# Modulated layer: normalised mixing branches, output projection and squared-ReLU feed-forward

A Trainium2 kernel in Tile, and a series of changes to it. Each change is traced through the code, then its result is given.

The kernel keeps activations as eight 128-partition blocks: `HL` holds high and low parts for the matmuls and `big` the fp32 values. `mm3` multiplies split operands in three TensorE passes, and it advances a Python `clock` by which `pump` traces suspended generator tasks, such as norms and residuals, between matmuls. Most weights stream through tag "r", are split into tag "t" ahead of use by `want` or `hlsplit`, and smaller tiles come from tags "h" and "y"; eight PSUM banks rotate under tag "b". Most of the feed-forward part runs as seven-product block multiplications in `FF1` and `FF2`, traced from one sorted event list. Data dependences are ordered by generated semaphores, while `tc.issue_after` adds queue order for `behind()` and for the copies in `hlsplit`.

## The inputs

The reference program's inputs, by name, type and shape:

~~~text
x: float32 [1, 1024, 1024]
c: float32 [1, 1024]
w_ada: float32 [1, 1024, 6144]
b_ada: float32 [1, 6144]
g_pre_mix: float32 [1, 1024]
g_post_mix: float32 [1, 1024]
w_in: float32 [1, 1024, 1792]
gm_ln_g: float32 [1, 256]
gm_ln_b: float32 [1, 256]
gm_w_s: float32 [1, 4, 128, 128]
gm_b_s: float32 [1, 4, 128]
rg_conv_w: float32 [1, 4, 512]
rg_conv_b: float32 [1, 512]
rg_w_a: float32 [1, 2, 8, 64, 64]
rg_b_a: float32 [1, 2, 8, 64]
rg_w_x: float32 [1, 2, 8, 64, 64]
rg_b_x: float32 [1, 2, 8, 64]
rg_lam: float32 [1, 2, 8, 64]
ft_w: float32 [1, 4, 64, 64]
ft_b: float32 [1, 4, 64]
g_mix_out: float32 [1, 1024]
w_out: float32 [1, 1024, 1024]
g_pre_ff: float32 [1, 1024]
g_post_ff: float32 [1, 1024]
w_ff1: float32 [1, 1024, 4096]
w_ff2: float32 [1, 4096, 1024]
~~~

## The kernel

This version passes the check below. Parts that the changes do not touch are left out, as marked.

~~~python
from contextlib import nullcontext
import concourse.bass as bass
import concourse.tile as tile
from concourse import mybir
from concourse._compat import with_exitstack
F32 = mybir.dt.float32
F32R = mybir.dt.float32r
AF = mybir.ActivationFunctionType
ALU = mybir.AluOpType
PSUM = bass.MemoryType.PSUM
MUL, ADD, SUB = ALU.mult, ALU.add, ALU.subtract
D = 1024
S = 1024
DFF = 4096
NK = 8
EPS = 1e-6
HALF = ((0, 512), (512, 1024))
PV = {}
_n = 0
for _name, _w in (("b_ada", 48), ("g_pre_mix", 8), ("g_post_mix", 8), ("g_pre_ff", 8), ("g_post_ff", 8),
                  ("g_mix_out", 8), ("conv_w", 16), ("conv_b", 4), ("b_a", 8), ("b_x", 8), ("lam", 8),
                  ("ft_b", 2), ("ln_g", 2), ("ln_b", 2)):
    PV[_name] = (_n, _w)
    _n += _w
NPV = _n
@with_exitstack
def trunk(ctx, tc, xT, c, pv, ident, w_ada, w_k, w_in, w_v, gates, k1, k2, k3, gmft, w_out, w_ff1, w_ff2, out):
    nc = tc.nc
    const = ctx.enter_context(tc.tile_pool(name="const", bufs=1))
    pool = ctx.enter_context(tc.tile_pool(name="pool", bufs=20))
    psum = ctx.enter_context(tc.tile_pool(name="psum", bufs=8, space=PSUM))
    dram = ctx.enter_context(tc.tile_pool(name="dram", bufs=1, space=bass.MemoryType.DRAM))
    V, A, G, T = nc.vector, nc.scalar, nc.gpsimd, nc.tensor
    def tt(name, dt=F32, n=1024):
        return pool.tile([128, n], dt, tag="t", name=name)
    def th(name, dt=F32, n=512):
        return pool.tile([128, n], dt, tag="h", name=name, bufs=7)
    def pb(name="pb"):
        return psum.tile([128, 512], F32, tag="b", name=name)
    def pa(name="pa"):
        return [pb(name), pb(name)]
    def act2(out, ps, func, **kw):
        for h, (a, b) in enumerate(HALF):
            A.activation(out=out[:, a:b], in_=ps[h], func=func, **kw)
    def ctile(name, n, dt=F32, bufs=1):
        return const.tile([128, n], dt, name=name, tag=name, bufs=bufs)
    pvt = ctile("pvt", NPV)
    idt = ctile("idt", 128)
    ones = ctile("ones", 128)
    eps = ctile("eps", 1)
    mod = ctile("mod", 48)
    ab = ctile("ab", 56)
    sp = ctile("sp", 64)
    HL = const.tile([128, 8, 2, 1024], F32R, name="HL", tag="HL")
    big = const.tile([128, 8, 1024], F32, name="big", tag="big")
    x1d = dram.tile([8, 128, 1024], F32, name="x1d", tag="x1d")
    a1, b1, a2, b2, g1, g2, bp1 = (ab[:, i * 8:i * 8 + 8] for i in range(7))
    def col(name, i, n=1):
        a = PV[name][0] + i
        return pvt[:, a:a + n]
    clock = [0.0]
    tasks = []
    busy = [False]
    class Task:
        def __init__(self, gen, delay):
            self.gen, self.at, self.done = gen, clock[0] + delay, False
            tasks.append(self)
        def step(self):
            busy[0] = True
            try:
                self.at = clock[0] + (next(self.gen) or 0.0)
            except StopIteration:
                self.done = True
                tasks.remove(self)
            busy[0] = False
    def spawn(gen, delay=0.0):
        return Task(gen, delay)
    def pump():
        if busy[0]:
            return
        n = 0
        while n < 64:
            due = [t for t in tasks if t.at <= clock[0]]
            if not due:
                return
            min(due, key=lambda t: t.at).step()
            n += 1
    def join(*ts):
        for t in ts:
            while not t.done:
                t.step()
    pe = [None]
    def behind():
        return tc.issue_after(pe[0]) if pe[0] is not None else nullcontext()
    def mm(o, w, x, start, stop, more=False):
        pe[0] = T.matmul(o, w, x, start=start, stop=stop, skip_group_check=more).ins
        n = 1
        for d in o.shape[1:]:
            n *= d
        clock[0] += n / 2400.0 * (4 if w.dtype == F32 else 1)
    def mm3(outs, wh, wl, xs, start, stop, more=False):
        n = len(outs)
        for i in range(n):
            mm(outs[i], wh, xs[i][0], start, False, more)
        for i in range(n):
            mm(outs[i], wh, xs[i][1], False, False, more)
        for i in range(n):
            mm(outs[i], wl, xs[i][0], False, stop, more)
        pump()
    def load(src, n=1024, name="raw", tag="r"):
        r = pool.tile([128, n], F32, tag=tag, name=name, bufs={"r": 4}.get(tag))
        nc.sync.dma_start(out=r, in_=src)
        return r
    def split(src, n=1024, hi=None, lo=None, eng=None):
        hi = tt("hi", F32R, n) if hi is None else hi
        lo = tt("lo", F32R, n) if lo is None else lo
        A.copy(hi, src)
        (eng or V).tensor_tensor(out=lo, in0=src, in1=hi, op=SUB)
        return hi, lo
    wlist = []
    for m in (0, 1, 4, 5):
        wlist.append((("in", m), w_in[m], G))
    for i in range(2):
        wlist.append((("v", i), w_v[i], G))
    for m in (6, 7):
        wlist.append((("in", m), w_in[m], G))
    KO = (6, 7, 0, 1, 2, 3, 4, 5)
    for k in KO:
        wlist.append((("out", k), w_out[k], G))
    for f in range(4):
        wlist.append((("1", f), w_ff1[f], V))
    for b in (0, 1):
        for f in (2 * b, 2 * b + 1):
            wlist.append((("2", f), w_ff2[f], V))
    for f in (30, 31):
        wlist.append((("2", f), w_ff2[f], V))
    windex = {key: i for i, (key, _, _) in enumerate(wlist)}
    wtile, wpos = {}, [0]
    def prep_to(i):
        while wpos[0] <= min(i, len(wlist) - 1):
            key, src, eng = wlist[wpos[0]]
            wtile[key] = split(load(src, tag="r"), eng=eng)
            wpos[0] += 1
    def want(key, ahead=2):
        prep_to(windex[key] + ahead)
        return wtile[key]
    def hx(k, a, b):
        return HL[:, k, 0, a:b], HL[:, k, 1, a:b]
    def rstd(ss, n, dst, w=512):
        c = w // 128
        with behind():
            for i in range(c):
                mm(dst[:, i:i + 1], ss[:, i * 128:(i + 1) * 128], ones[:, 0:1], True, True)
        sd = ctile("sd", 8, bufs=4)
        dg = ctile("dg", 512)
        A.activation(out=sd[:, 0:c], in_=dst[:, 0:c], func=AF.Sqrt, scale=1.0 / n, bias=eps)
        V.reciprocal(sd[:, 4:4 + c], sd[:, 0:c])
        V.tensor_tensor(out=dg[:, 0:w].rearrange("p (i j) -> p i j", i=c),
                        in0=idt.unsqueeze(1).to_broadcast([128, c, 128]),
                        in1=sd[:, 4:4 + c].unsqueeze(2).to_broadcast([128, c, 128]), op=MUL)
        yield 2.6
        with behind():
            mm(dst[:, 0:w], ones, dg[:, 0:w], True, True)
    def run(gen):
        for _ in gen:
            pass
    nc.sync.dma_start(out=pvt, in_=pv)
    cond = tt("cond")
    nc.sync.dma_start(out=cond, in_=c)
    G.memset(ones, 1.0)
    G.memset(eps, EPS)
    def load_x(hh, m):
        a, b = HALF[hh]
        nc.sync.dma_start(out=big[:, m:m + 2, a:b], in_=xT[m:m + 2, :, a:b].rearrange("m p s -> p m s"))
    for m in range(0, 8, 2):
        load_x(0, m)
        if m == 0:
            nc.sync.dma_start(out=idt, in_=ident)
    sg = tt("sg")
    A.activation(out=sg, in_=cond, func=AF.Tanh, scale=0.5)
    V.tensor_scalar(out=sg, in0=sg, scalar1=1.0, scalar2=0.5, op0=ADD, op1=MUL)
    V.tensor_tensor(out=cond, in0=cond, in1=sg, op=MUL)
    def xsum(hh, m, ss, eng):
        a, b = HALF[hh]
        for k in (m, m + 1):
            if k == 0:
                A.activation(out=ss, in_=big[:, k, a:b], func=AF.Square)
                continue
            sq = th("sq")
            A.activation(out=sq, in_=big[:, k, a:b], func=AF.Square)
            eng.tensor_tensor(out=ss, in0=ss, in1=sq, op=ADD)
    wr, ar, wka, wkb = {}, {}, {}, {}
    def stage_load(k):
        wr[k] = load(w_k[k], 768, "wkr", "r")
        ar[k] = (load(w_ada[8 + k], tag="t"), load(w_ada[k], tag="t"))
    def stage_mod(k):
# ... lines 197 to 203 left out
        if k % 2 == 0:
            wka[k // 2] = tt("wka", F32R)
        wa, wb = wka[k // 2], tt("wkb", F32R)
        o = (k % 2) * 512
        split(raw[:, 0:256], 256, wa[:, o:o + 256], wa[:, o + 256:o + 512])
        split(raw[:, 256:768], 512, wb[:, 0:512], wb[:, 512:1024])
        wkb[k] = wb
        A.activation(out=r0, in_=r0, func=AF.Copy, accum_out=mod[:, k:k + 1])
        V.tensor_scalar(out=b1[:, k:k + 1], in0=mod[:, k:k + 1], scalar1=col("b_ada", k), scalar2=None, op0=ADD)
    def stage_h(k, hh, rx):
        a, b = HALF[hh]
        xk = big[:, k, a:b]
        V.scalar_tensor_tensor(out=xk, in0=xk, scalar=a1[:, k:k + 1], in1=rx[hh], op0=MUL, op1=MUL)
        A.activation(out=HL[:, k, 0, a:b], in_=xk, func=AF.Identity, bias=b1[:, k:k + 1])
        V.scalar_tensor_tensor(out=HL[:, k, 1, a:b], in0=xk, scalar=b1[:, k:k + 1], in1=HL[:, k, 0, a:b],
                               op0=ADD, op1=SUB)
    def kw(k, m):
        if m < 2:
            o = (k % 2) * 512 + m * 128
            return wka[k // 2][:, o:o + 128], wka[k // 2][:, o + 256:o + 384]
        o = (m - 2) * 128
        return wkb[k][:, o:o + 128], wkb[k][:, o + 512:o + 640]
    def stage_mm(k, hh, ps, ms):
        for m in ms:
            mm3([ps[m]], *kw(k, m), [hx(k, *HALF[hh])], k == 0, k == 7)
    rx = pa("rx")
    ss0 = th("ss")
    for m in range(0, 8, 2):
        xsum(0, m, ss0, V)
    stage_load(0)
    stage_load(1)
    V.tensor_scalar(out=bp1, in0=col("b_ada", 8, 8), scalar1=1.0, scalar2=None, op0=ADD)
    run(rstd(ss0, D, rx[0]))
    stage_mod(0)
    stage_h(0, 0, rx)
    stage_load(2)
    stage_mod(1)
    ss1 = th("ss")
    ps = [pb("zk%d" % i) for i in range(6)]
    def evac_z(m, ps, hh, eng):
        a, b = HALF[hh]
        src = ps[m]
        if eng is A:
            A.copy(big[:, 2 + m, a:b], src)
        else:
            V.tensor_copy(big[:, 2 + m, a:b], src)
    for k in range(8):
# ... lines 251 to 301 left out
    def ada(blk):
        r = load(w_ada[blk], tag="r")
        V.scalar_tensor_tensor(out=r, in0=r, scalar=1.0, in1=cond, op0=MUL, op1=MUL,
                               accum_out=mod[:, blk:blk + 1])
    def vec(dst, blk, gname, one):
        V.tensor_tensor(out=dst, in0=mod[:, blk:blk + 8], in1=col("b_ada", blk, 8), op=ADD)
        if one:
            V.tensor_scalar(out=dst, in0=dst, scalar1=1.0, scalar2=None, op0=ADD)
        if gname:
            V.tensor_tensor(out=dst, in0=dst, in1=col(gname, 0, 8), op=MUL)
    def ada_all():
        for blk in range(16, 48):
            ada(blk)
            yield 2.6
        vec(g1, 16, "g_post_mix", False)
        vec(b2, 24, None, False)
        vec(a2, 32, "g_pre_ff", True)
        vec(g2, 40, "g_post_ff", False)
    def z_mm(m, halves=(0, 1), p=None, ahead=2):
        wh, wl = want(("in", m), ahead)
        p = pa("z") if p is None else p
        for k in range(8):
            cs = slice(k * 128, k * 128 + 128)
            mm3([p[h] for h in halves], wh[:, cs], wl[:, cs],
                [hx(k, *HALF[h]) for h in halves], k == 0, k == 7)
        return p
    xr_t, xs_t = {}, {}
    def conv(t):
        z = big[:, 2 + t, :]
        xr = tt("xr")
        V.tensor_scalar(out=xr, in0=z, scalar1=col("conv_w", 8 + t), scalar2=col("conv_b", t), op0=MUL, op1=ADD)
        for k, (o0, o1, i0, i1) in ((0, (2, 1024, 0, 1022)), (1, (1, 1024, 0, 1023)), (3, (0, 1023, 1, 1024))):
            V.scalar_tensor_tensor(out=xr[:, o0:o1], in0=z[:, i0:i1], scalar=col("conv_w", k * 4 + t),
                                   in1=xr[:, o0:o1], op0=MUL, op1=ADD)
            yield 0.9
        xr_t[t] = xr
        xs_t[t] = split(xr)
    gs_t = {}
    def gate_w(t):
        gr = load(gates[t], 512, "graw")
        gs = tt("gs", F32R)
        split(gr, 512, gs[:, 0:512], gs[:, 512:1024])
        gs_t[t] = gs
# ... lines 345 to 405 left out
    def ysplit(k, hh):
        a, b = HALF[hh]
        split(big[:, k, a:b], 512, HL[:, k, 0, a:b], HL[:, k, 1, a:b])
# ... lines 409 to 425 left out
    def ft_fold(t):
        z = big[:, 6 + t, :]
        P = tt("pq")
# ... lines 429 to 432 left out
        F = tt("fo")
# ... lines 434 to 443 left out
    def ft_g():
        gt = th("ftg")
        p = pb("gp")
        for t in range(2):
            for i in range(2):
                o = (t * 2 + i) * 128
                mm(p[:, o:o + 128], kt[2][:, 514 + i * 128:642 + i * 128], gm[:, 768 + t * 128:896 + t * 128],
                   True, True)
        A.copy(gt, p)
        return gt
    def ft_a(t, F, ex, gt):
        p = pa("fa")
        for j in range(8):
            o = (t * 2 + j // 4) * 128
            mm(p[j // 4][:, (j % 4) * 128:(j % 4) * 128 + 128], F[:, j * 128:j * 128 + 128], gt[:, o:o + 128], True, True)
            pump()
        q = pb("fx")
        mm(q[:, 0:128], ex, gt[:, t * 256:t * 256 + 128], True, True)
        at, ax = tt("at"), th("ax", F32, 128)
        act2(at, p, AF.Copy)
        A.copy(ax, q[:, 0:128])
        return at, ax
# ... lines 466 to 490 left out
    def rg_all():
        for t in range(4):
            if t + 1 < 4:
                gate_w(t + 1)
                nxt = conv(t + 1)
            else:
                nxt = iter(())
            for w in rg(t):
                yield w
                next(nxt, None)
            for w in nxt:
                yield w
# ... lines 503 to 519 left out
    F = [ft_fold(t) for t in range(2)]
    for t in range(1):
        act2(big[:, t, :], z_mm(t, ahead=1), AF.Copy)
    FA = [ft_a(t, *F[t], gt) for t in range(2)]
# ... lines 524 to 546 left out
    def vchunk(n):
        return vs[n // 4][:, (n % 4) * 256:(n % 4) * 256 + 256]
# ... lines 549 to 564 left out
    def smix():
# ... lines 566 to 571 left out
        for t in range(2):
            cs = slice(t * 128, t * 128 + 128)
            V.scalar_tensor_tensor(out=tg[:, cs], in0=p[:, cs], scalar=col("ln_b", t), in1=bsb[:, cs],
                                   op0=MUL, op1=ADD)
        out = []
        for t in range(2):
            p = pa("sp")
            for n in range(8):
                for h in (2 * t, 2 * t + 1):
                    q = (h % 2) * 64
                    mm(p[n // 4][q:q + 64, (n % 4) * 128:(n % 4) * 128 + 128], vchunk(n)[:, h * 64:h * 64 + 64],
                       wsT[:, h * 128:h * 128 + 128], True, True)
                pump()
            s = tt("sg")
            for h, (a, b) in enumerate(HALF):
                V.scalar_tensor_tensor(out=s[:, a:b].rearrange("p (n q) -> p n q", n=4),
                                       in0=p[h].rearrange("p (n q) -> p n q", n=4), scalar=col("ln_g", t),
                                       in1=tg[:, t * 128:t * 128 + 128].unsqueeze(1).to_broadcast([128, 4, 128]),
                                       op0=MUL, op1=ADD)
            out.append(s)
        return out
    def gate(t, p, halves):
        a, b = HALF[halves[0]][0], HALF[halves[-1]][1]
        g = th("gg", F32, b - a)
        for h in halves:
            A.activation(out=g[:, HALF[h][0] - a:HALF[h][1] - a], in_=p[h], func=AF.Gelu_apprx_tanh)
        y = big[:, 2 + t, a:b]
        V.tensor_tensor(out=y, in0=y, in1=g, op=MUL)
    pz = [pa("z"), pa("z")]
    for t in range(2):
        z_mm(6 + t, (0,), pz[t])
        gate(2 + t, pz[t], (0,))
    join(tln)
    sgt = smix()
    for t in range(2):
        V.tensor_tensor(out=big[:, t, :], in0=big[:, t, :], in1=sgt[t], op=MUL)
    tgf.append(spawn(norm_group((0, 1), 256), 2.0))
    def norm_rg(hh):
        a, b = HALF[hh]
        s = th("gss")
        for j, k in enumerate((2, 3, 4, 5)):
            if j == 0:
                A.activation(out=s, in_=big[:, k, a:b], func=AF.Square)
            else:
                q = th("gsq")
                A.activation(out=q, in_=big[:, k, a:b], func=AF.Square)
                V.tensor_tensor(out=s, in0=s, in1=q, op=ADD)
        yield 2.6
        rp = pb("grs")
        yield from rstd(s, 512, rp)
        for k in (2, 3, 4, 5):
            yk = big[:, k, a:b]
            V.scalar_tensor_tensor(out=yk, in0=yk, scalar=col("g_mix_out", k), in1=rp, op0=MUL, op1=MUL)
            ysplit(k, hh)
    tn0 = spawn(norm_rg(0), 0.6)
    for t in range(2):
        z_mm(6 + t, (1,), pz[t])
        gate(2 + t, pz[t], (1,))
    join(*tgf)
    for k in KO[0:4]:
        ysplit(k, 0)
    for k in KO[0:4]:
        ysplit(k, 1)
    tn1 = spawn(norm_rg(1), 0.6)
    osum = {}
    def o_evac(m, hh, p):
        a, b = HALF[hh]
        A.copy(big[:, m, a:b], p)
        if m == 0:
            osum[hh] = th("os")
            A.activation(out=osum[hh], in_=p, func=AF.Square)
        else:
            q = th("oq")
            A.activation(out=q, in_=p, func=AF.Square)
            V.tensor_tensor(out=osum[hh], in0=osum[hh], in1=q, op=ADD)
    def proj(hh, outer, late):
        a, b = HALF[hh]
        n = 4 if outer else 0
        ps = [pb("op%d" % i) for i in range(n)]
        for j, k in enumerate(KO if outer else ()):
            if j == 4:
                join(*late)
            wh, wl = want(("out", k))
            for m in range(n):
                cs = slice(m * 128, m * 128 + 128)
                mm3([ps[m]], wh[:, cs], wl[:, cs], [hx(k, a, b)], j == 0, j == 7)
        for m in range(n):
            o_evac(m, hh, ps[m])
        for m in range(n, 8):
            q = pb("op")
            cs = slice(m * 128, m * 128 + 128)
            for j, k in enumerate(KO):
                wh, wl = wtile["out", k]
                mm3([q], wh[:, cs], wl[:, cs], [hx(k, a, b)], j == 0, j == 7)
            o_evac(m, hh, q)
    def load_half(src, m, hh):
        a, b = HALF[hh]
        xh = pool.tile([128, 512], F32, tag="y", name="xh", bufs=6)
        nc.sync.dma_start(out=xh, in_=src[m][:, a:b])
        return xh
    def resid(hh):
        a, b = HALF[hh]
        r1 = pb("r1")
        yield from rstd(osum[hh], D, r1)
        s = th("xs")
        for m in range(8):
            o = big[:, m, a:b]
            V.scalar_tensor_tensor(out=o, in0=o, scalar=g1[:, m:m + 1], in1=r1, op0=MUL, op1=MUL)
            V.tensor_tensor(out=o, in0=o, in1=load_half(xT, m, hh), op=ADD)
            nc.scalar.dma_start(out=x1d[m][:, a:b], in_=o)
            if m == 0:
                A.activation(out=s, in_=o, func=AF.Square)
            else:
                q = th("xq")
                A.activation(out=q, in_=o, func=AF.Square)
                V.tensor_tensor(out=s, in0=s, in1=q, op=ADD)
            yield 2.1
        yield 2.0
        r2 = pb("r2")
        yield from rstd(s, D, r2)
        for m in range(8):
            o = big[:, m, a:b]
            u = th("u2")
            V.scalar_tensor_tensor(out=u, in0=o, scalar=a2[:, m:m + 1], in1=r2, op0=MUL, op1=MUL)
            A.activation(out=HL[:, m, 0, a:b], in_=u, func=AF.Identity, bias=b2[:, m:m + 1])
            V.scalar_tensor_tensor(out=HL[:, m, 1, a:b], in0=u, scalar=b2[:, m:m + 1], in1=HL[:, m, 0, a:b],
                                   op0=ADD, op1=SUB)
            yield 1.2
    proj(0, True, (tn0,))
    join(tn1, tad)
    tr0 = spawn(resid(0), 0.5)
    proj(1, False, ())
    join(tr0)
    ft = {}
    def ff1(f, halves, ahead=2):
        wh, wl = want(("1", f), ahead)
        p = {h: pb("f1") for h in halves}
        a, b = HALF[halves[0]][0], HALF[halves[-1]][1]
        if len(halves) == 2:
            hi, lo = tt("fh", F32R), tt("fl", F32R)
            for h in halves:
                ft[f, h] = (hi[:, HALF[h][0]:HALF[h][1]], lo[:, HALF[h][0]:HALF[h][1]])
            ft[f] = (hi, lo)
        else:
            hl = tt("fhl", F32R)
            hi, lo = ft[f, halves[0]] = hl[:, 0:512], hl[:, 512:1024]
        for k in range(8):
            cs = slice(k * 128, k * 128 + 128)
            mm3([p[h] for h in halves], wh[:, cs], wl[:, cs],
                [hx(k, *HALF[h]) for h in halves], k == 0, k == 7)
        r = tt("fr", F32, b - a)
        for h in halves:
            A.activation(out=r[:, HALF[h][0] - a:HALF[h][1] - a], in_=p[h], func=AF.Relu)
        A.activation(out=hi, in_=r, func=AF.Square)
        V.tensor_tensor(out=r, in0=r, in1=r, op=MUL)
        V.tensor_tensor(out=lo, in0=r, in1=hi, op=SUB)
    def ff2(b, halves, first, ahead=2):
        fs = (2 * b, 2 * b + 1)
        ws = [want(("2", f), ahead) for f in fs]
        for m in range(8):
            p = {h: pb("f2") for h in halves}
            cs = slice(m * 128, m * 128 + 128)
            for j, f in enumerate(fs):
                mm3([p[h] for h in halves], ws[j][0][:, cs], ws[j][1][:, cs],
                    [ft[f, h] for h in halves], j == 0, j == 1)
            for h in halves:
                acc = big[:, m, HALF[h][0]:HALF[h][1]]
                if first:
                    V.tensor_copy(acc, p[h])
                else:
                    V.tensor_tensor(out=acc, in0=acc, in1=p[h], op=ADD)
    order = [None]
    def hlsplit(raw, eng, name):
        t = tt(name, F32R)
        with tc.issue_after(order[0]) if order[0] is not None else nullcontext():
            order[0] = A.copy(t[:, 0:512], raw).ins
        eng.tensor_tensor(out=t[:, 512:1024], in0=raw, in1=t[:, 0:512], op=SUB)
        return t[:, 0:512], t[:, 512:1024]
    def comb(x, y, op, eng, name):
        t = th(name)
        eng.tensor_tensor(out=t, in0=x, in1=y, op=op)
        return t
    hT = {}
    def h_comb(p):
        def raw(k, h):
            t = th("hr")
            a, b = HALF[h]
            G.tensor_tensor(out=t, in0=HL[:, k, 0, a:b], in1=HL[:, k, 1, a:b], op=ADD)
            return t
        b11, b12 = raw(p, 0), raw(p, 1)
        T1 = comb(b12, b11, SUB, V, "hT")
# ... lines 763 to 769 left out
        hT["M6", p] = hlsplit(T2, V, "hc")
        dst = HL[:, p, 0, 512:1024], HL[:, p, 1, 512:1024]
        A.copy(dst[0], T4)
        V.tensor_tensor(out=dst[1], in0=T4, in1=dst[0], op=SUB)
        hT["M4", p] = dst
        hT["M1", p] = hx(p, 0, 512)
        hT["M2", p] = hx(4 + p, 0, 512)
        hT["M3", p] = hx(4 + p, 512, 1024)
    O1 = ("M1", "M2", "M6", "M5", "M7", "M4", "M3")
    O2 = ("M2", "M1", "M4", "M5", "M7", "M3", "M6")
    class FF1:
        def __init__(self, b):
            self.b, self.S, self.W = b, {}, {}
        def load(self):
            b = self.b
            wa, wb = (load(w_ff1[f]) for f in (2 * b, 2 * b + 1))
            self.a = wa[:, 0:512], wa[:, 512:1024], wb[:, 0:512], wb[:, 512:1024]
        def prep(self, i):
            a11, a12, a21, a22 = self.a
            S, q = self.S, O1[i]
            if q == "M6":
                S[1] = comb(a21, a22, ADD, G, "S1")
                S[2] = comb(S[1], a11, SUB, G, "S2")
            raw = {"M1": lambda: a11, "M2": lambda: a12, "M4": lambda: a22, "M5": lambda: S[1],
                   "M6": lambda: S[2], "M7": lambda: comb(a11, a21, SUB, G, "S3"),
                   "M3": lambda: comb(a12, S[2], SUB, V, "S4")}[q]()
            self.W[q] = hlsplit(raw, G, "wc")
        def step(self, i):
            q = O1[i]
            if i == 0:
                self.y = [pool.tile([128, 512], F32, tag="y", name="y", bufs=6) for _ in range(4)]
            c11, c12, c21, c22 = self.y
            first = q != "M2"
            if first:
                self.p = pb("f1")
                if q == "M5":
                    self.p5 = self.p
            p = self.p
            wh, wl = self.W.pop(q)
            for k in range(4):
                cs = slice(k * 128, k * 128 + 128)
                mm3([p], wh[:, cs], wl[:, cs], [hT[q, k]], first and k == 0, k == 3, not first)
            if q == "M1":
                A.copy(c21, p)
            elif q == "M2":
                A.activation(out=c11, in_=p, func=AF.Relu)
                A.activation(out=c11, in_=c11, func=AF.Square)
            elif q == "M6":
                V.tensor_tensor(out=c21, in0=c21, in1=p, op=ADD)
            elif q == "M5":
                V.tensor_tensor(out=c12, in0=c21, in1=p, op=ADD)
            elif q == "M7":
                V.tensor_tensor(out=c21, in0=c21, in1=p, op=ADD)
                V.tensor_tensor(out=c22, in0=c21, in1=self.p5, op=ADD)
            elif q == "M4":
                V.tensor_tensor(out=c21, in0=c21, in1=p, op=SUB)
                self.act(c21)
            else:
                V.tensor_tensor(out=c12, in0=c12, in1=p, op=ADD)
                self.act(c12)
                self.act(c22)
                ya_t[self.b] = self.y
        def act(self, c):
            A.activation(out=c, in_=c, func=AF.Relu)
            A.activation(out=c, in_=c, func=AF.Square)
    class FF2:
        def __init__(self, b):
            self.b, self.S, self.W, self.X = b, {}, {}, {}
        def load(self):
            b = self.b
            ra, rb = (load(w_ff2[f]) for f in (2 * b, 2 * b + 1))
            self.a = ra[:, 0:512], rb[:, 0:512], ra[:, 512:1024], rb[:, 512:1024]
        def prep(self, i):
            a11, a12, a21, a22 = self.a
            S, q = self.S, O2[i]
            if q == "M5":
                S[1] = comb(a21, a22, ADD, G, "S1")
            if q == "M3":
                S[2] = comb(S[1], a11, SUB, G, "S2")
            raw = {"M1": lambda: a11, "M2": lambda: a12, "M4": lambda: a22, "M5": lambda: S[1],
                   "M6": lambda: S[2], "M7": lambda: comb(a11, a21, SUB, G, "S3"),
                   "M3": lambda: comb(S[2], a12, SUB, V, "S4")}[q]()
            self.W[q] = hlsplit(raw, G, "wc")
        def xprep(self, i):
            b11, b12, b21, b22 = ya_t[self.b]
            S, q = self.S, O2[i]
            if q == "M4":
                S["T1"] = comb(b12, b11, SUB, V, "T1")
                S["T2"] = comb(b22, S["T1"], SUB, V, "T2")
            raw = {"M1": lambda: b11, "M2": lambda: b21, "M3": lambda: b22, "M5": lambda: S["T1"],
                   "M6": lambda: S["T2"], "M4": lambda: comb(S["T2"], b21, SUB, V, "T4"),
                   "M7": lambda: comb(b22, b12, SUB, V, "T3")}[q]()
            self.X[q] = hlsplit(raw, V, "xc")
        def step(self, i):
            q = O2[i]
            first = q not in ("M1", "M5", "M3")
            if first:
                self.p = [pb("f2") for _ in range(4)]
            ps = self.p
            wh, wl = self.W.pop(q)
            x = self.X.pop(q)
            for m in range(4):
                cs = slice(m * 128, m * 128 + 128)
                mm3([ps[m]], wh[:, cs], wl[:, cs], [x], first, True, not first)
            for m in range(4):
                acc, op = {"M2": (big[:, 4 + m, 0:512], SUB), "M1": (big[:, m, 0:512], ADD),
                           "M4": (big[:, 4 + m, 0:512], SUB), "M5": (big[:, 4 + m, 512:1024], ADD),
                           "M7": (big[:, 4 + m, 0:512], ADD), "M3": (big[:, m, 512:1024], ADD),
                           "M6": (big[:, 4 + m, 0:512], ADD)}[q]
                V.tensor_tensor(out=acc, in0=acc, in1=ps[m], op=op)
    ya_t = {}
    def last(b, lo, hi):
        fs = (2 * b, 2 * b + 1)
        ws = [want(("2", f)) for f in fs]
        n = hi - lo
        sm = th("fs", F32, n)
        for m in range(8):
            p = pb("f3")[:, 0:n]
            cs = slice(m * 128, m * 128 + 128)
            for j, f in enumerate(fs):
                mm3([p], ws[j][0][:, cs], ws[j][1][:, cs], [(ft[f][0][:, lo:hi], ft[f][1][:, lo:hi])], j == 0, j == 1)
            acc = big[:, m, lo:hi]
            V.tensor_tensor(out=acc, in0=acc, in1=p, op=ADD)
            if m == 0:
                A.activation(out=sm, in_=acc, func=AF.Square)
            else:
                q = th("fq", F32, n)
                A.activation(out=q, in_=acc, func=AF.Square)
                V.tensor_tensor(out=sm, in0=sm, in1=q, op=ADD)
        return sm
    def finish(sm, lo, hi):
        n = hi - lo
        xin = []
        for m in range(0, 8, 2):
            xh = tt("xh", F32, 2 * n).rearrange("p (m s) -> p m s", m=2)
            nc.sync.dma_start(out=xh, in_=x1d[m:m + 2, :, lo:hi].rearrange("m p s -> p m s"))
            xin.append(xh)
        r = pb("r3")
        yield from rstd(sm, D, r, n)
        for m in range(8):
            o = big[:, m, lo:hi]
            V.scalar_tensor_tensor(out=o, in0=o, scalar=g2[:, m:m + 1], in1=r[:, 0:n], op0=MUL, op1=MUL)
            (G if m % 3 == 1 else V).tensor_tensor(out=o, in0=o, in1=xin[m // 2][:, m % 2, :], op=ADD)
            if m % 2 == 1:
                nc.sync.dma_start(out=out[m - 1:m + 1, :, lo:hi].rearrange("m p s -> p m s"),
                                  in_=big[:, m - 1:m + 1, lo:hi])
            yield 0.9
    tr1 = spawn(resid(1), 0.5)
    for f in range(4):
        ff1(f, (0,), min(2, 3 - f))
    ff2(0, (0,), True, 1)
    ff2(1, (0,), False, 0)
    join(tr1)
    def h_all():
        for p in range(4):
            h_comb(p)
            yield 4.0
    B0 = 2
    b1s = {b: FF1(b) for b in range(B0, 16)}
    b2s = {b: FF2(b) for b in range(B0, 15)}
    b1s[B0].load()
    for f in range(4):
        ff1(f, (1,))
    th_ = spawn(h_all(), 0.0)
    ff2(0, (1,), True)
    ff2(1, (1,), False)
    join(th_)
    for m in range(4):
        V.tensor_tensor(out=big[:, m, 512:1024], in0=big[:, 4 + m, 512:1024], in1=big[:, m, 512:1024], op=SUB)
        V.tensor_tensor(out=big[:, 4 + m, 512:1024], in0=big[:, 4 + m, 512:1024], in1=big[:, 4 + m, 0:512], op=SUB)
        V.tensor_tensor(out=big[:, 4 + m, 0:512], in0=big[:, 4 + m, 0:512], in1=big[:, m, 0:512], op=SUB)
    OFF, LEAD, XLEAD, LOAD = 3.0, 4.0, 3.0, 8.0
    ev = []
    for b in range(B0, 16):
        t0 = 14.0 * (b - B0)
        if b > B0:
            ev.append((t0 - LOAD, b1s[b].load, ()))
        for i in range(7):
            ev.append((t0 + 2 * i - LEAD, b1s[b].prep, (i,)))
            ev.append((t0 + 2 * i, b1s[b].step, (i,)))
        if b < 15:
            t0 += 14.0 + OFF
            ev.append((t0 - LOAD, b2s[b].load, ()))
            for i in range(7):
                ev.append((t0 + 2 * i - LEAD, b2s[b].prep, (i,)))
                ev.append((t0 + 2 * i - XLEAD, b2s[b].xprep, (i,)))
                ev.append((t0 + 2 * i, b2s[b].step, (i,)))
    for _, fn, args in sorted(ev, key=lambda e: e[0]):
        fn(*args)
    for j, f in enumerate((30, 31)):
        hi, lo = tt("fh", F32R), tt("fl", F32R)
        for h, (a, b) in enumerate(HALF):
            split(ya_t[15][2 * j + h], 512, hi[:, a:b], lo[:, a:b])
        ft[f] = (hi, lo)
    for m in range(4):
        V.tensor_tensor(out=big[:, 4 + m, 0:512], in0=big[:, 4 + m, 0:512], in1=big[:, m, 0:512], op=ADD)
    for m in range(4):
        G.tensor_tensor(out=big[:, 4 + m, 512:1024], in0=big[:, 4 + m, 512:1024], in1=big[:, 4 + m, 0:512], op=ADD)
        G.tensor_tensor(out=big[:, m, 512:1024], in0=big[:, 4 + m, 512:1024], in1=big[:, m, 512:1024], op=SUB)
    tf = None
    for lo, hi in ((0, 512), (512, 768), (768, 1024)):
        sm = last(15, lo, hi)
        if tf is not None:
            join(tf)
        tf = spawn(finish(sm, lo, hi), 0.6)
    join(tf)
def _layout(inp):
    import numpy as np
    f = lambda n: np.asarray(inp[n])
    cols = lambda v: v.reshape(-1, 128).T
    dt = f("x").dtype
    pv = np.concatenate([
        cols(f("b_ada")[0]), cols(f("g_pre_mix")[0]), cols(f("g_post_mix")[0]), cols(f("g_pre_ff")[0]),
        cols(f("g_post_ff")[0]), cols(f("g_mix_out")[0]), cols(f("rg_conv_w")[0].reshape(-1)),
        cols(f("rg_conv_b")[0]), cols(f("rg_b_a")[0].reshape(-1)), cols(f("rg_b_x")[0].reshape(-1)),
        cols(f("rg_lam")[0].reshape(-1)), cols(f("ft_b")[0].reshape(-1)), cols(f("gm_ln_g")[0]),
        cols(f("gm_ln_b")[0])], axis=1)
    w_in = f("w_in")[0]
    wi = w_in.reshape(8, 128, 14, 128).transpose(2, 1, 0, 3).reshape(14, 128, 1024)[:8]
    wv = w_in[:, 256:512].reshape(2, 4, 128, 256).transpose(0, 2, 1, 3).reshape(2, 128, 1024)
    gates = np.zeros((4, 128, 2, 2, 128), dt)
    for j, n in enumerate(("rg_w_a", "rg_w_x")):
        w = f(n)[0].reshape(2, 4, 2, 64, 64)
        for e in range(2):
            gates[:, e * 64:e * 64 + 64, :, j, e * 64:e * 64 + 64] = w[:, :, e].transpose(1, 2, 0, 3)
    gates = gates.reshape(4, 128, 512)
    ftw = np.zeros((128, 2, 128), dt)
    w = f("ft_w")[0].reshape(2, 2, 64, 64)
    for e in range(2):
        ftw[e * 64:e * 64 + 64, :, e * 64:e * 64 + 64] = w[:, e].transpose(1, 0, 2)
    bs = np.repeat(f("gm_b_s")[0].reshape(2, 2, 1, 128), 64, axis=2).reshape(2, 128, 128).transpose(1, 0, 2)
    gmft = np.concatenate([f("gm_w_s")[0].transpose(2, 0, 1).reshape(128, 512), bs.reshape(128, 256),
                           ftw.reshape(128, 256)], axis=1)
    tw = 2 * np.pi / S
    t = np.arange(128)[:, None]
    p = np.arange(257)[None, :]
    o = 2 * np.arange(256)[None, :] + 1
    c2 = np.zeros((128, 257))
    c2[0] = 1.0 - 2.0 * (np.arange(257) % 2)
    k1 = np.concatenate([np.cos(tw * (2 * p * t % S)), np.cos(tw * (2 * p * (t + 128) % S)), c2], axis=1)
    u = np.arange(64)
    ang = 2 * np.pi * (u[:, None] * u[None, :] % 64) / 64
    ch = np.zeros((128, 2, 128))
    for e in range(2):
        ch[e * 64:e * 64 + 64, 0, e * 64:e * 64 + 64] = np.cos(ang) / 256
        ch[e * 64:e * 64 + 64, 1, e * 64:e * 64 + 64] = np.sin(ang) / 256
    k2 = np.concatenate([np.sin(tw * (2 * p * t % S)), np.sin(tw * (2 * p * (t + 128) % S)), ch.reshape(128, 256)], axis=1)
    k3 = np.concatenate([np.cos(tw * (o * t % S)), np.cos(tw * (o * (t + 128) % S)),
                         np.sin(tw * (o * (t + 1) % S)), np.sin(tw * (o * (t + 129) % S))], axis=1)
    f32 = np.float32
    return {
        "xT": f("x")[0].T.reshape(8, 128, 1024),
        "c": np.broadcast_to(f("c")[0], (128, 1024)),
        "pv": pv,
        "ident": np.eye(128, dtype=f32),
        "w_ada": f("w_ada")[0].T.reshape(48, 128, 1024),
        "w_k": w_in[:, 1024:].reshape(8, 128, 768),
        "w_in": wi,
        "w_v": wv,
        "gates": gates,
        "k1": k1.astype(f32), "k2": k2.astype(f32), "k3": k3.astype(f32),
        "gmft": gmft,
        "w_out": f("w_out")[0].reshape(8, 128, 1024),
        "w_ff1": f("w_ff1")[0].reshape(8, 128, 32, 128).transpose(2, 1, 0, 3).reshape(32, 128, 1024),
        "w_ff2": f("w_ff2")[0].reshape(32, 128, 1024),
    }
def kernel(**inputs):
# ... lines 1037 to 1041 left out
    for name, a in _layout(inputs).items():
        a = np.ascontiguousarray(a)
        arrays[f"in_{name}_dram"] = a
        args.append(nc.dram_tensor(f"in_{name}_dram", a.shape, mybir.dt.from_np(a.dtype), kind="ExternalInput").ap())
    args.append(nc.dram_tensor("out_0_dram", (8, 128, 1024), F32, kind="ExternalOutput").ap())
    with tile.TileContext(nc) as tc:
        trunk(tc, *args)
    r = run_bass_kernel_spmd(nc, [arrays], core_ids=[0])
    o = r.results[0]["out_0_dram"].reshape(1024, 1024)
    return np.ascontiguousarray(o.T)[None]
~~~

## The check

Each version is built for the chip and then run in the instruction-level simulator with its race detector on. The run must end, and the outputs must be finite and agree with the reference within bounds. A version can fail by a data race (a PSUM bank conflict among them), a semaphore race, a deadlock, NaN or inf, wrong values, a read of memory that it has not written, or a refusal by the build. The simulator fills memory that was never written with NaN and refuses most reads of bytes that still belong to an earlier tile. Tile gives a tile its slot at its first write; tiles of one tag take their slots in the order in which the code first writes them, while other ready work may be reordered; a deadlock over slots is found when the kernel is built.

## Change 1, to the kernel above

~~~diff
--- before.py
+++ after.py
@@ -27,14 +27,14 @@
 def trunk(ctx, tc, xT, c, pv, ident, w_ada, w_k, w_in, w_v, gates, k1, k2, k3, gmft, w_out, w_ff1, w_ff2, out):
     nc = tc.nc
     const = ctx.enter_context(tc.tile_pool(name="const", bufs=1))
-    pool = ctx.enter_context(tc.tile_pool(name="pool", bufs=20))
+    pool = ctx.enter_context(tc.tile_pool(name="pool", bufs=19))
     psum = ctx.enter_context(tc.tile_pool(name="psum", bufs=8, space=PSUM))
     dram = ctx.enter_context(tc.tile_pool(name="dram", bufs=1, space=bass.MemoryType.DRAM))
     V, A, G, T = nc.vector, nc.scalar, nc.gpsimd, nc.tensor
     def tt(name, dt=F32, n=1024):
         return pool.tile([128, n], dt, tag="t", name=name)
     def th(name, dt=F32, n=512):
-        return pool.tile([128, n], dt, tag="h", name=name, bufs=7)
+        return pool.tile([128, n], dt, tag="h", name=name, bufs=9)
     def pb(name="pb"):
         return psum.tile([128, 512], F32, tag="b", name=name)
     def pa(name="pa"):
@@ -107,9 +107,10 @@
         for i in range(n):
             mm(outs[i], wl, xs[i][0], False, stop, more)
         pump()
+    ld = [None]
     def load(src, n=1024, name="raw", tag="r"):
         r = pool.tile([128, n], F32, tag=tag, name=name, bufs={"r": 4}.get(tag))
-        nc.sync.dma_start(out=r, in_=src)
+        ld[0] = nc.sync.dma_start(out=r, in_=src).ins
         return r
     def split(src, n=1024, hi=None, lo=None, eng=None):
         hi = tt("hi", F32R, n) if hi is None else hi
@@ -148,9 +149,11 @@
         return HL[:, k, 0, a:b], HL[:, k, 1, a:b]
     def rstd(ss, n, dst, w=512):
         c = w // 128
+        ss = ss if isinstance(ss, list) else [ss]
         with behind():
             for i in range(c):
-                mm(dst[:, i:i + 1], ss[:, i * 128:(i + 1) * 128], ones[:, 0:1], True, True)
+                for j, t in enumerate(ss):
+                    mm(dst[:, i:i + 1], t[:, i * 128:(i + 1) * 128], ones[:, 0:1], j == 0, j == len(ss) - 1)
         sd = ctile("sd", 8, bufs=4)
         dg = ctile("dg", 512)
         A.activation(out=sd[:, 0:c], in_=dst[:, 0:c], func=AF.Sqrt, scale=1.0 / n, bias=eps)
~~~

The change gives the pool default, and with it tag "t", 19 slots and tag "h" nine, records each load's DMA in `ld[0]`, and lets `rstd` sum a list of tiles. Two things are to be checked: whether the tiles of tag "t" can all get slots, in order of first write, from 19, and whether the start and stop flags in `rstd` give each column of `dst` its complete sum.

Tags "h", "r" and "y" name their own bufs, so `bufs=19` sizes "t" alone. The pool takes 76 + 18 + 16 + 12 = 122 KB, as many as 80 + 14 + 16 + 12. `proj` holds eight `w_out` pairs, 16 tiles, and by its last key `want`, looking two entries on, has split four more. The twentieth tile waits, but the matmuls that read the sixteen need only `HL`, PSUM banks and tiles already written, and `o_evac` and `resid` draw on "h" and "y". So `proj(1, False, ())` ends and returns the slots. In the event loop M5, M6 and M7 of `hT` and the pairs of `("2", 30)` and `("2", 31)` keep at most 16 slots; "wc" and "xc" tiles are written in the order in which the steps read them, at most two for a step, so the other slots empty from the oldest of these.

In `rstd` a single tile becomes a list of one: `j == 0` and `j == len(ss) - 1` are both true, so each column is one complete matmul. A longer list starts on its first tile and stops on its last. By the Trainium skill's PSUM page a start clears bits, not data, so finished columns stay. `ld[0]` is only recorded.

Verdict: it passes the check.

Result: the version passed the check.

## Change 2, on top of change 1

~~~diff
--- before.py
+++ after.py
@@ -27,14 +27,14 @@
 def trunk(ctx, tc, xT, c, pv, ident, w_ada, w_k, w_in, w_v, gates, k1, k2, k3, gmft, w_out, w_ff1, w_ff2, out):
     nc = tc.nc
     const = ctx.enter_context(tc.tile_pool(name="const", bufs=1))
-    pool = ctx.enter_context(tc.tile_pool(name="pool", bufs=19))
+    pool = ctx.enter_context(tc.tile_pool(name="pool", bufs=20))
     psum = ctx.enter_context(tc.tile_pool(name="psum", bufs=8, space=PSUM))
     dram = ctx.enter_context(tc.tile_pool(name="dram", bufs=1, space=bass.MemoryType.DRAM))
     V, A, G, T = nc.vector, nc.scalar, nc.gpsimd, nc.tensor
     def tt(name, dt=F32, n=1024):
         return pool.tile([128, n], dt, tag="t", name=name)
     def th(name, dt=F32, n=512):
-        return pool.tile([128, n], dt, tag="h", name=name, bufs=9)
+        return pool.tile([128, n], dt, tag="h", name=name, bufs=8)
     def pb(name="pb"):
         return psum.tile([128, 512], F32, tag="b", name=name)
     def pa(name="pa"):
@@ -669,7 +669,7 @@
             o_evac(m, hh, q)
     def load_half(src, m, hh):
         a, b = HALF[hh]
-        xh = pool.tile([128, 512], F32, tag="y", name="xh", bufs=6)
+        xh = pool.tile([128, 512], F32, tag="y", name="xh", bufs=5)
         nc.sync.dma_start(out=xh, in_=src[m][:, a:b])
         return xh
     def resid(hh):
@@ -800,7 +800,7 @@
         def step(self, i):
             q = O1[i]
             if i == 0:
-                self.y = [pool.tile([128, 512], F32, tag="y", name="y", bufs=6) for _ in range(4)]
+                self.y = [pool.tile([128, 512], F32, tag="y", name="y", bufs=5) for _ in range(4)]
             c11, c12, c21, c22 = self.y
             first = q != "M2"
             if first:
@@ -885,7 +885,7 @@
         fs = (2 * b, 2 * b + 1)
         ws = [want(("2", f)) for f in fs]
         n = hi - lo
-        sm = th("fs", F32, n)
+        sm = [th("fs", F32, n) for _ in range(2)]
         for m in range(8):
             p = pb("f3")[:, 0:n]
             cs = slice(m * 128, m * 128 + 128)
@@ -893,26 +893,32 @@
                 mm3([p], ws[j][0][:, cs], ws[j][1][:, cs], [(ft[f][0][:, lo:hi], ft[f][1][:, lo:hi])], j == 0, j == 1)
             acc = big[:, m, lo:hi]
             V.tensor_tensor(out=acc, in0=acc, in1=p, op=ADD)
-            if m == 0:
-                A.activation(out=sm, in_=acc, func=AF.Square)
+            if m < 2:
+                A.activation(out=sm[m], in_=acc, func=AF.Square)
             else:
                 q = th("fq", F32, n)
                 A.activation(out=q, in_=acc, func=AF.Square)
-                V.tensor_tensor(out=sm, in0=sm, in1=q, op=ADD)
+                (G if m % 2 else V).tensor_tensor(out=sm[m % 2], in0=sm[m % 2], in1=q, op=ADD)
         return sm
+    def load_x1(lo, hi):
+        n = hi - lo
+        g = 1024 // n
+        xin = []
+        for m in range(0, 8, g):
+            xh = tt("xh", F32, g * n).rearrange("p (m s) -> p m s", m=g)
+            with tc.issue_after(ld[0]):
+                nc.sync.dma_start(out=xh, in_=x1d[m:m + g, :, lo:hi].rearrange("m p s -> p m s"))
+            xin += [xh[:, i, :] for i in range(g)]
+        return xin
     def finish(sm, lo, hi):
         n = hi - lo
-        xin = []
-        for m in range(0, 8, 2):
-            xh = tt("xh", F32, 2 * n).rearrange("p (m s) -> p m s", m=2)
-            nc.sync.dma_start(out=xh, in_=x1d[m:m + 2, :, lo:hi].rearrange("m p s -> p m s"))
-            xin.append(xh)
+        xin = load_x1(lo, hi)
         r = pb("r3")
         yield from rstd(sm, D, r, n)
         for m in range(8):
             o = big[:, m, lo:hi]
             V.scalar_tensor_tensor(out=o, in0=o, scalar=g2[:, m:m + 1], in1=r[:, 0:n], op0=MUL, op1=MUL)
-            (G if m % 3 == 1 else V).tensor_tensor(out=o, in0=o, in1=xin[m // 2][:, m % 2, :], op=ADD)
+            G.tensor_tensor(out=o, in0=o, in1=xin[m], op=ADD)
             if m % 2 == 1:
                 nc.sync.dma_start(out=out[m - 1:m + 1, :, lo:hi].rearrange("m p s -> p m s"),
                                   in_=big[:, m - 1:m + 1, lo:hi])
~~~

The change resizes tags "t", "h" and "y", splits the sum in `last` over two tiles, moves the `x1d` loads to `load_x1` behind `ld[0]`, and puts `finish`'s adds on GpSimd. Two things are to be checked: whether the two tiles of `sm` together hold every square when `rstd` sums them, and whether five "y" slots let each `FF1` block get its four tiles while `FF2.xprep` still reads earlier ones.

In `last`, m = 0 and 1 write `sm[0]` and `sm[1]`; m = 2, 4, 6 are added to `sm[0]` on VectorE and m = 3, 5, 7 to `sm[1]` on GpSimd, all in SBUF. For each column `rstd` runs a starting matmul on `sm[0]` and a stopping one on `sm[1]`, in traced order on TensorE's queue. Each column therefore sums all eight squares, and the next start clears bits, not finished data.

Counted from a new block's `t0`, `FF1.step` first writes `c21`, `c11`, `c12`, `c22` at 0, 2, 6 and 8. The `xprep` calls of the preceding block last read old `c21` and `c11` at 4 (T4, T1), `c12` at 8 (T3) and `c22` at 10. New `c21` takes the fifth slot. New `c11` waits for T1 and new `c12` for T4; T1, T2 and T4 read only old tiles and one another and, with S1 and S2, use five of eight "h" slots. They free two "y" slots, for `c11` and `c12`. T3 is traced before new `c22` is written and frees old `c12`. Every wait ends.

Verdict: it passes the check.

Result: the version passed the check.

## Change 3, on top of change 2

~~~diff
--- before.py
+++ after.py
@@ -107,10 +107,9 @@
         for i in range(n):
             mm(outs[i], wl, xs[i][0], False, stop, more)
         pump()
-    ld = [None]
     def load(src, n=1024, name="raw", tag="r"):
         r = pool.tile([128, n], F32, tag=tag, name=name, bufs={"r": 4}.get(tag))
-        ld[0] = nc.sync.dma_start(out=r, in_=src).ins
+        nc.sync.dma_start(out=r, in_=src)
         return r
     def split(src, n=1024, hi=None, lo=None, eng=None):
         hi = tt("hi", F32R, n) if hi is None else hi
@@ -906,8 +905,7 @@
         xin = []
         for m in range(0, 8, g):
             xh = tt("xh", F32, g * n).rearrange("p (m s) -> p m s", m=g)
-            with tc.issue_after(ld[0]):
-                nc.sync.dma_start(out=xh, in_=x1d[m:m + g, :, lo:hi].rearrange("m p s -> p m s"))
+            nc.sync.dma_start(out=xh, in_=x1d[m:m + g, :, lo:hi].rearrange("m p s -> p m s"))
             xin += [xh[:, i, :] for i in range(g)]
         return xin
     def finish(sm, lo, hi):
@@ -923,6 +921,43 @@
                 nc.sync.dma_start(out=out[m - 1:m + 1, :, lo:hi].rearrange("m p s -> p m s"),
                                   in_=big[:, m - 1:m + 1, lo:hi])
             yield 0.9
+    def last128(b, lo, hi):
+        fs = (2 * b, 2 * b + 1)
+        ws = [want(("2", f)) for f in fs]
+        xh = tt("xh").rearrange("p (m s) -> p m s", m=8)
+        nc.sync.dma_start(out=xh, in_=x1d[:, :, lo:hi].rearrange("m p s -> p m s"))
+        r = pb("r4")
+        sq, og = [], []
+        for g in range(2):
+            p = pb("f4")
+            for i in range(4):
+                cs = slice((g * 4 + i) * 128, (g * 4 + i) * 128 + 128)
+                for j, f in enumerate(fs):
+                    mm3([p[:, i * 128:i * 128 + 128]], ws[j][0][:, cs], ws[j][1][:, cs],
+                        [(ft[f][0][:, lo:hi], ft[f][1][:, lo:hi])], j == 0, j == 1)
+            acc = big[:, 4 * g:4 * g + 4, lo:hi]
+            V.tensor_tensor(out=acc, in0=acc, in1=p.rearrange("p (m s) -> p m s", m=4), op=ADD)
+            q = th("fq")
+            A.activation(out=q.rearrange("p (m s) -> p m s", m=4), in_=acc, func=AF.Square)
+            sq += [q[:, i * 128:i * 128 + 128] for i in range(4)]
+        for m in range(8):
+            A.activation(out=big[:, m, lo:hi], in_=big[:, m, lo:hi], func=AF.Copy, scale=g2[:, m:m + 1])
+        with behind():
+            for i, q in enumerate(sq):
+                mm(r[:, 0:1], q, ones[:, 0:1], i == 0, i == 7)
+        sd = ctile("sd", 8, bufs=4)
+        dg = th("dgl", F32, 128)
+        A.activation(out=sd[:, 0:1], in_=r[:, 0:1], func=AF.Sqrt, scale=1.0 / D, bias=eps)
+        V.reciprocal(sd[:, 4:5], sd[:, 0:1])
+        V.tensor_scalar(out=dg[:, 0:128], in0=idt, scalar1=sd[:, 4:5], scalar2=None, op0=MUL)
+        yield 0.5
+        with behind():
+            mm(r[:, 0:128], ones, dg[:, 0:128], True, True)
+        for g in range(2):
+            acc = big[:, 4 * g:4 * g + 4, lo:hi]
+            V.tensor_tensor(out=acc, in0=acc, in1=r[:, 0:128].unsqueeze(1).to_broadcast([128, 4, 128]), op=MUL)
+            V.tensor_tensor(out=acc, in0=acc, in1=xh[:, 4 * g:4 * g + 4, :], op=ADD)
+            nc.sync.dma_start(out=out[4 * g:4 * g + 4, :, lo:hi].rearrange("m p s -> p m s"), in_=acc)
     tr1 = spawn(resid(1), 0.5)
     for f in range(4):
         ff1(f, (0,), min(2, 3 - f))
@@ -975,13 +1010,12 @@
     for m in range(4):
         G.tensor_tensor(out=big[:, 4 + m, 512:1024], in0=big[:, 4 + m, 512:1024], in1=big[:, 4 + m, 0:512], op=ADD)
         G.tensor_tensor(out=big[:, m, 512:1024], in0=big[:, 4 + m, 512:1024], in1=big[:, m, 512:1024], op=SUB)
-    tf = None
-    for lo, hi in ((0, 512), (512, 768), (768, 1024)):
-        sm = last(15, lo, hi)
-        if tf is not None:
-            join(tf)
-        tf = spawn(finish(sm, lo, hi), 0.6)
-    join(tf)
+    sm = last(15, 0, 512)
+    tf = spawn(finish(sm, 0, 512), 3.0)
+    sm = last(15, 512, 896)
+    tg = spawn(finish(sm, 512, 896), 2.4)
+    run(last128(15, 896, 1024))
+    join(tf, tg)
 def _layout(inp):
     import numpy as np
     f = lambda n: np.asarray(inp[n])
~~~

The change drops `ld[0]` and the ordering of the `x1d` loads, and finishes with pieces of 512, 384 and 128 columns, the last in `last128` with a "dgl" tile. Two things are to be checked: whether the unordered `x1d` loads still follow the writes of `x1d` and get "t" slots, and whether "dgl" can get its "h" slot while a `finish` task is suspended in `rstd`.

`resid` writes `x1d` with `nc.scalar.dma_start(out=x1d[m][:, a:b], in_=o)`, and `join(tr0)` and `join(tr1)` trace all of these writes before any load. The loads name the same `x1d` tile, so the scheduler sees a read after a write and waits on the stores' semaphores; `issue_after` only placed the loads behind a weight load. At the end "t" holds four tiles of `("2", 30)` and `("2", 31)`, four "fh" and "fl", and "xh" tiles numbering 4 + 4 + 1: 17 of 20 slots.

The second `finish` task comes due 2.4 into the 2.56 that the matmuls of `last128` add to `clock`. It traces its sums over `sm`, writes `dg` and suspends. "h" then has two `sm` tiles per task, two "fq" and "dgl", seven of eight, with every read of the `sm` and "fq" tiles already traced. The final matmul of `last128` reads "dgl" and needs no `dg` slot. It runs, and then the task's matmul queued behind it reads `dg`.

Verdict: it passes the check.

Result: the version passed the check.

## Change 4, to the kernel above

~~~diff
--- before.py
+++ after.py
@@ -27,14 +27,14 @@
 def trunk(ctx, tc, xT, c, pv, ident, w_ada, w_k, w_in, w_v, gates, k1, k2, k3, gmft, w_out, w_ff1, w_ff2, out):
     nc = tc.nc
     const = ctx.enter_context(tc.tile_pool(name="const", bufs=1))
-    pool = ctx.enter_context(tc.tile_pool(name="pool", bufs=20))
+    pool = ctx.enter_context(tc.tile_pool(name="pool", bufs=19))
     psum = ctx.enter_context(tc.tile_pool(name="psum", bufs=8, space=PSUM))
     dram = ctx.enter_context(tc.tile_pool(name="dram", bufs=1, space=bass.MemoryType.DRAM))
     V, A, G, T = nc.vector, nc.scalar, nc.gpsimd, nc.tensor
     def tt(name, dt=F32, n=1024):
         return pool.tile([128, n], dt, tag="t", name=name)
     def th(name, dt=F32, n=512):
-        return pool.tile([128, n], dt, tag="h", name=name, bufs=7)
+        return pool.tile([128, n], dt, tag="h", name=name, bufs=9)
     def pb(name="pb"):
         return psum.tile([128, 512], F32, tag="b", name=name)
     def pa(name="pa"):
@@ -108,7 +108,7 @@
             mm(outs[i], wl, xs[i][0], False, stop, more)
         pump()
     def load(src, n=1024, name="raw", tag="r"):
-        r = pool.tile([128, n], F32, tag=tag, name=name, bufs={"r": 4}.get(tag))
+        r = pool.tile([128, n], F32, tag=tag, name=name, bufs={"r": 3}.get(tag))
         nc.sync.dma_start(out=r, in_=src)
         return r
     def split(src, n=1024, hi=None, lo=None, eng=None):
~~~

The change gives the pool default, and with it tag "t", 19 slots, raises tag "h" to nine, and lowers tag "r" to three. Two things are to be checked: whether 19 slots serve all tiles of tag "t" in order of first write, and whether three "r" slots serve the raw weights that `FF1.load` and `FF2.load` hold until their last `prep`, given the copy order in `hlsplit`.

With 19 "t" slots, `proj` holds 16 `w_out` tiles while `want` splits four more. The twentieth waits for matmuls that need no later "t" tile, so that wait ends.

`b1s[3].load`, at event time 6, and `b2s[2].load`, at 9, each bring two raw tiles. Once block 2's own `FF1` pair is gone, `wa` and `wb` of `b1s[3]` and `ra` of `b2s[2]` fill the three "r" slots, and `rb` waits. At 13 `b2s[2].prep(0)` takes M2, that is `a12 = rb[:, 0:512]`, and `hlsplit` queues each later copy of its own behind that copy through `order[0]`.

No holder can leave. `ra` has its M1 copy at 15, behind the copy at 13. `wb` has its M4 copy of `a22` at 20, also behind it. `wa` is read by the S4 comb at 22, the first write of an "h" tile; the S1 comb of `b2s[2]` at 19 comes earlier in that tag and reads `a22`, part of `rb`. So `rb` needs a slot whose release needs `rb`, and the circle is closed.

Verdict: it deadlocks.

Result: the version deadlocked.

~~~text
DeadlockException: Deadlock detected!
Tile raw_3587 (needed by I-3588, InstDMACopy from kernel.py::112) is waiting for a slot of tag 'r' of pool 'pool' (bufs=3); all of that tag's slots are held by raw_3561, raw_3563, raw_3585.
If the tiles on a line above must be live at the same time, raise bufs= for their tag or give some of them another tag.
  line 1047, in kernel: with tile.TileContext(nc) as tc:
~~~

## Change 5, on top of change 2

~~~diff
--- before.py
+++ after.py
@@ -923,6 +923,44 @@
                 nc.sync.dma_start(out=out[m - 1:m + 1, :, lo:hi].rearrange("m p s -> p m s"),
                                   in_=big[:, m - 1:m + 1, lo:hi])
             yield 0.9
+    def last128(b, lo, hi):
+        fs = (2 * b, 2 * b + 1)
+        ws = [want(("2", f)) for f in fs]
+        xh = tt("xh").rearrange("p (m s) -> p m s", m=8)
+        with tc.issue_after(ld[0]):
+            nc.sync.dma_start(out=xh, in_=x1d[:, :, lo:hi].rearrange("m p s -> p m s"))
+        r = pb("r4")
+        sq, og = [], []
+        for g in range(2):
+            p = pb("f4")
+            for i in range(4):
+                cs = slice((g * 4 + i) * 128, (g * 4 + i) * 128 + 128)
+                for j, f in enumerate(fs):
+                    mm3([p[:, i * 128:i * 128 + 128]], ws[j][0][:, cs], ws[j][1][:, cs],
+                        [(ft[f][0][:, lo:hi], ft[f][1][:, lo:hi])], j == 0, j == 1)
+            acc = big[:, 4 * g:4 * g + 4, lo:hi]
+            V.tensor_tensor(out=acc, in0=acc, in1=p.rearrange("p (m s) -> p m s", m=4), op=ADD)
+            q = th("fq")
+            A.activation(out=q.rearrange("p (m s) -> p m s", m=4), in_=acc, func=AF.Square)
+            sq += [q[:, i * 128:i * 128 + 128] for i in range(4)]
+        for m in range(8):
+            A.activation(out=big[:, m, lo:hi], in_=big[:, m, lo:hi], func=AF.Copy, scale=g2[:, m:m + 1])
+        with behind():
+            for i, q in enumerate(sq):
+                mm(r[:, 0:1], q, ones[:, 0:1], i == 0, i == 7)
+        sd = ctile("sd", 8, bufs=4)
+        dg = ctile("dg", 512)
+        A.activation(out=sd[:, 0:1], in_=r[:, 0:1], func=AF.Sqrt, scale=1.0 / D, bias=eps)
+        V.reciprocal(sd[:, 4:5], sd[:, 0:1])
+        V.tensor_scalar(out=dg[:, 0:128], in0=idt, scalar1=sd[:, 4:5], scalar2=None, op0=MUL)
+        yield 0.5
+        with behind():
+            mm(r[:, 0:128], ones, dg[:, 0:128], True, True)
+        for g in range(2):
+            acc = big[:, 4 * g:4 * g + 4, lo:hi]
+            V.tensor_tensor(out=acc, in0=acc, in1=r[:, 0:128].unsqueeze(1).to_broadcast([128, 4, 128]), op=MUL)
+            V.tensor_tensor(out=acc, in0=acc, in1=xh[:, 4 * g:4 * g + 4, :], op=ADD)
+            nc.sync.dma_start(out=out[4 * g:4 * g + 4, :, lo:hi].rearrange("m p s -> p m s"), in_=acc)
     tr1 = spawn(resid(1), 0.5)
     for f in range(4):
         ff1(f, (0,), min(2, 3 - f))
@@ -975,13 +1013,12 @@
     for m in range(4):
         G.tensor_tensor(out=big[:, 4 + m, 512:1024], in0=big[:, 4 + m, 512:1024], in1=big[:, 4 + m, 0:512], op=ADD)
         G.tensor_tensor(out=big[:, m, 512:1024], in0=big[:, 4 + m, 512:1024], in1=big[:, m, 512:1024], op=SUB)
-    tf = None
-    for lo, hi in ((0, 512), (512, 768), (768, 1024)):
-        sm = last(15, lo, hi)
-        if tf is not None:
-            join(tf)
-        tf = spawn(finish(sm, lo, hi), 0.6)
-    join(tf)
+    sm = last(15, 0, 512)
+    tf = spawn(finish(sm, 0, 512), 3.0)
+    sm = last(15, 512, 896)
+    tg = spawn(finish(sm, 512, 896), 2.4)
+    run(last128(15, 896, 1024))
+    join(tf, tg)
 def _layout(inp):
     import numpy as np
     f = lambda n: np.asarray(inp[n])
~~~

The change ends the kernel with pieces of 512, 384 and 128 columns, the last in a new `last128` that writes its diagonal into the one-slot `dg`. Two things are to be checked: whether every `dg` tile's reading matmul can run before the next `dg` tile's first write, given `behind()` and suspended `finish` tasks, and whether the "h" slots cover the pending `sm` tiles and "fq".

`rstd` writes `dg`, yields 2.6, and traces the matmul that reads it only when resumed, under `behind()`. The first task, delayed 3.0, does both within the second `last`, whose 16 `mm3` calls add 7.68 to `clock`. The second task, delayed 2.4, comes due within the 16 `mm3` calls of `last128`, which add 2.56. It writes `dg`, takes the only slot and suspends. No `pump` of `last128` comes 2.6 later, and `run` traces `last128` to its end before `join(tf, tg)` resumes the task.

The `V.tensor_scalar` of `last128` must first-write its own `dg`, so it waits for that slot. The slot is freed by the suspended task's matmul. `behind()` queues that matmul after `pe[0]`, by then `mm(r[:, 0:128], ones, dg[:, 0:128], True, True)` of `last128`. That matmul reads the very `dg` tile that has no slot.

Tag "h" has room: two `sm` tiles per task and two "fq" are six of eight. The circle over the single `dg` slot remains and cannot open.

Verdict: it deadlocks.

Result: the version deadlocked.

~~~text
DeadlockException: Deadlock detected!
Tile dg_8258 (needed by I-8261, InstTensorScalarPtr from kernel.py::955) is waiting for a slot of tag 'dg' (without tag= or offset=, a tile's tag is its name) of pool 'const' (bufs=1); all of that tag's slots are held by dg_8234.
If the tiles on a line above must be live at the same time, raise bufs= for their tag or give some of them another tag.
  line 1093, in kernel: with tile.TileContext(nc) as tc:
~~~
